# Mixer output projection: last tile and its post-norm split into token halves, with the sample-state updates and PE warm-up rescheduled

A Trainium2 kernel in raw Bass, reviewed for correctness before it was run.

## The reference

~~~python
import jax, jax.numpy as jnp
from jax import lax
import numpy as np
D_MODEL = 1024
BATCH = 1
SEQ = 512
DEPTH = 2
DEC_BATCH = 8
DEC_SEQ = 4
PAST_LEN = 4096
PAGE_SIZE = 128
MIX_WIDTH = D_MODEL
H_GLA = 4
DV_GLA = (MIX_WIDTH // 2) // H_GLA
DK_GLA = DV_GLA // 2
GATE_RANK = 16
GATE_TEMP = 16.0
H_RET = 4
DK_RET = (MIX_WIDTH // 2) // H_RET
DV_RET = DK_RET
D_FF = ((8 * D_MODEL // 3 + 127) // 128) * 128
CHUNK = 64
ROPE_BASE = 10000.0
EPS = 1e-6
PROJ_SIZES = (H_GLA * DK_GLA, H_GLA * DK_GLA, H_GLA * DV_GLA, H_GLA * DV_GLA, GATE_RANK,
              H_RET * DK_RET, H_RET * DK_RET, H_RET * DV_RET, H_RET * DV_RET)
PROJ_COLS = sum(PROJ_SIZES)
kernel_name = "hymba_gla_retnet_macaron_step"
def rmsnorm(x, g):
    xf = x.astype(jnp.float32)
    y = xf * lax.rsqrt(jnp.mean(xf * xf, axis=-1, keepdims=True) + EPS)
    return (y * g.astype(jnp.float32)).astype(x.dtype)
def swiglu(x, w_gu, w_down):
    gate, up = jnp.split(x @ w_gu, 2, axis=-1)
    return (jax.nn.silu(gate) * up) @ w_down
def head_rmsnorm(o, g, dtype):
    B, T, H, dv = o.shape
    y = o * lax.rsqrt(jnp.mean(o * o, axis=-1, keepdims=True) + EPS)
    return (y.reshape(B, T, H * dv) * g.astype(jnp.float32)).astype(dtype)
def rotary(x, pos):
    half = x.shape[-1] // 2
    inv_freq = ROPE_BASE ** (-jnp.arange(half, dtype=jnp.float32) / half)
    ang = pos[:, None] * inv_freq[None, :]
    cos = jnp.cos(ang)[None, :, None, :]
    sin = jnp.sin(ang)[None, :, None, :]
    x1, x2 = x[..., :half], x[..., half:]
    return jnp.concatenate([x1 * cos - x2 * sin, x1 * sin + x2 * cos], axis=-1)
def to_chunks(x):
    B, T, H, d = x.shape
    n = -(-T // CHUNK)
    x = jnp.pad(x, ((0, 0), (0, n * CHUNK - T), (0, 0), (0, 0)))
    return x.reshape(B, n, CHUNK, H, d).transpose(1, 0, 3, 2, 4)
def from_chunks(o, T):
    n, B, H, C, d = o.shape
    return o.transpose(1, 0, 3, 2, 4).reshape(B, n * C, H, d)[:, :T]
def causal_mask():
    return jnp.tril(jnp.ones((CHUNK, CHUNK), dtype=bool))
def gla_chunk(S, inp):
    q, k, v, lg = inp
    b = jnp.cumsum(lg, axis=2)
    o_inter = jnp.einsum('bhtk,bhkv->bhtv', q * jnp.exp(b), S)
    diff = b[:, :, :, None, :] - b[:, :, None, :, :]
    decay = jnp.exp(jnp.where(causal_mask()[:, :, None], diff, -jnp.inf))
    A = jnp.einsum('bhtk,bhsk,bhtsk->bhts', q, k, decay)
    o = o_inter + jnp.einsum('bhts,bhsv->bhtv', A, v)
    b_last = b[:, :, -1:, :]
    S_new = jnp.exp(b_last[:, :, 0, :])[..., None] * S + jnp.einsum('bhsk,bhsv->bhkv', k * jnp.exp(b_last - b), v)
    return S_new, o
def ret_chunk(S, inp):
    q, k, v, lg = inp
    b = jnp.cumsum(lg[..., 0], axis=2)
    o_inter = jnp.exp(b)[..., None] * jnp.einsum('bhtk,bhkv->bhtv', q, S)
    D = jnp.exp(jnp.where(causal_mask(), b[:, :, :, None] - b[:, :, None, :], -jnp.inf))
    A = jnp.einsum('bhtk,bhsk->bhts', q, k) * D
    o = o_inter + jnp.einsum('bhts,bhsv->bhtv', A, v)
    b_last = b[:, :, -1:]
    S_new = jnp.exp(b_last[:, :, 0])[..., None, None] * S + jnp.einsum('bhsk,bhsv->bhkv', k * jnp.exp(b_last - b)[..., None], v)
    return S_new, o
def chunked_scan(step, S0, q, k, v, lg):
    T = q.shape[1]
    xs = tuple(to_chunks(a.astype(jnp.float32)) for a in (q, k, v, lg))
    S, o = lax.scan(step, S0.astype(jnp.float32), xs)
    return from_chunks(o, T), S
def mixer(h, pos, w_in, w_a2, b_a, gn_gla, gn_ret, w_out, s_gla, s_ret):
    B, T, _ = h.shape
    proj = h @ w_in
    offs, acc = [], 0
    for s in PROJ_SIZES[:-1]:
        acc += s
        offs.append(acc)
    q_a, k_a, v_a, g_a, a_lo, q_r, k_r, v_r, g_r = jnp.split(proj, offs, axis=-1)
    qa = q_a.reshape(B, T, H_GLA, DK_GLA) * (DK_GLA ** -0.5)
    ka = k_a.reshape(B, T, H_GLA, DK_GLA)
    va = v_a.reshape(B, T, H_GLA, DV_GLA)
    lg_a = jax.nn.log_sigmoid((a_lo @ w_a2 + b_a).astype(jnp.float32)).reshape(B, T, H_GLA, DK_GLA) / GATE_TEMP
    o_a, S_a = chunked_scan(gla_chunk, s_gla, qa, ka, va, lg_a)
    o_a = head_rmsnorm(o_a, gn_gla, h.dtype) * jax.nn.silu(g_a)
    qr = rotary(q_r.reshape(B, T, H_RET, DK_RET).astype(jnp.float32), pos)
    kr = rotary(k_r.reshape(B, T, H_RET, DK_RET).astype(jnp.float32), pos) * (DK_RET ** -0.5)
    vr = v_r.reshape(B, T, H_RET, DV_RET)
    log_gamma = jnp.log1p(-jnp.exp2(-5.0 - jnp.arange(H_RET, dtype=jnp.float32)))
    lg_r = jnp.broadcast_to(log_gamma[None, None, :, None], (B, T, H_RET, 1))
    o_r, S_r = chunked_scan(ret_chunk, s_ret, qr, kr, vr, lg_r)
    o_r = head_rmsnorm(o_r, gn_ret, h.dtype) * jax.nn.silu(g_r)
    out = jnp.concatenate([o_a, o_r], axis=-1) @ w_out
    return out, S_a.astype(s_gla.dtype), S_r.astype(s_ret.dtype)
def trunk(x, pos, s_gla, s_ret, norm_g, w1_gu, w1_down, w2_gu, w2_down,
          w_in, w_a2, b_a, gn_gla, gn_ret, w_out):
    new_gla, new_ret = [], []
    for l in range(DEPTH):
        n = norm_g[l]
        x = x + 0.5 * rmsnorm(swiglu(rmsnorm(x, n[0]), w1_gu[l], w1_down[l]), n[1])
        m, S_a, S_r = mixer(rmsnorm(x, n[2]), pos, w_in[l], w_a2[l], b_a[l], gn_gla[l], gn_ret[l], w_out[l],
                            s_gla[l], s_ret[l])
        x = x + rmsnorm(m, n[3])
        x = x + 0.5 * rmsnorm(swiglu(rmsnorm(x, n[4]), w2_gu[l], w2_down[l]), n[5])
        new_gla.append(S_a)
        new_ret.append(S_r)
    return x, jnp.stack(new_gla), jnp.stack(new_ret)
def setup_inputs(seed: int = 0) -> dict:
    key = jax.random.key(seed)
    ks = jax.random.split(key, 16)
    f = jnp.float32
    nrm = lambda k, shape, s: jax.random.normal(k, shape, f) * s
    return {
        "x_prompt": nrm(ks[0], (BATCH, SEQ, D_MODEL), 1.0),
        "x_sample": nrm(ks[1], (DEC_BATCH, DEC_SEQ, D_MODEL), 1.0),
        "state_gla": nrm(ks[2], (DEPTH, DEC_BATCH, H_GLA, DK_GLA, DV_GLA), 2.0),
        "state_ret": nrm(ks[3], (DEPTH, DEC_BATCH, H_RET, DK_RET, DV_RET), 2.0),
        "norm_g": 1.0 + nrm(ks[4], (DEPTH, 6, D_MODEL), 0.05),
        "w1_gu": nrm(ks[5], (DEPTH, D_MODEL, 2 * D_FF), D_MODEL ** -0.5),
        "w1_down": nrm(ks[6], (DEPTH, D_FF, D_MODEL), D_FF ** -0.5),
        "w2_gu": nrm(ks[7], (DEPTH, D_MODEL, 2 * D_FF), D_MODEL ** -0.5),
        "w2_down": nrm(ks[8], (DEPTH, D_FF, D_MODEL), D_FF ** -0.5),
        "w_in": nrm(ks[9], (DEPTH, D_MODEL, PROJ_COLS), D_MODEL ** -0.5),
        "w_a2": nrm(ks[10], (DEPTH, GATE_RANK, H_GLA * DK_GLA), GATE_RANK ** -0.5),
        "b_a": nrm(ks[11], (DEPTH, H_GLA * DK_GLA), 0.1),
        "gn_gla": 1.0 + nrm(ks[12], (DEPTH, H_GLA * DV_GLA), 0.05),
        "gn_ret": 1.0 + nrm(ks[13], (DEPTH, H_RET * DV_RET), 0.05),
        "w_out": nrm(ks[14], (DEPTH, MIX_WIDTH, D_MODEL), MIX_WIDTH ** -0.5),
    }
def reference(x_prompt, x_sample, state_gla, state_ret, norm_g, w1_gu, w1_down, w2_gu, w2_down,
              w_in, w_a2, b_a, gn_gla, gn_ret, w_out):
    params = (norm_g, w1_gu, w1_down, w2_gu, w2_down, w_in, w_a2, b_a, gn_gla, gn_ret, w_out)
    B, T, _ = x_prompt.shape
    zero_gla = jnp.zeros((DEPTH, B, H_GLA, DK_GLA, DV_GLA), x_prompt.dtype)
    zero_ret = jnp.zeros((DEPTH, B, H_RET, DK_RET, DV_RET), x_prompt.dtype)
    pos_p = jnp.arange(T, dtype=jnp.float32)
    y_prompt, gla_p, ret_p = trunk(x_prompt, pos_p, zero_gla, zero_ret, *params)
    Ts = x_sample.shape[1]
    pos_s = PAST_LEN + jnp.arange(Ts, dtype=jnp.float32)
    y_sample, gla_s, ret_s = trunk(x_sample, pos_s, state_gla, state_ret, *params)
    return (y_prompt, y_sample, gla_p, ret_p, gla_s, ret_s)
_drawn_inputs = setup_inputs
def setup_inputs(seed=0):
    import zlib
    import numpy as np
    out = dict(_drawn_inputs(seed))
    spreads = {}
    factors = {}
    for name, (base, spread) in spreads.items():
        noise = np.random.default_rng([zlib.crc32(name.encode()), seed]).standard_normal(out[name].shape)
        drawn = base * np.exp(spread * noise) if base else spread * noise
        out[name] = __import__('jax').numpy.asarray(drawn.astype(out[name].dtype))
    for name, factor in factors.items():
        out[name] = (out[name] * factor).astype(out[name].dtype)
    return out
~~~

## The kernel before

This version passed the check below.

Parts that the change does not touch are left out, as marked.

~~~python
from contextlib import ExitStack
import concourse.bass as bass
from concourse import mybir
F32 = mybir.dt.float32
F32R = mybir.dt.float32r
U8 = mybir.dt.uint8
ALU = mybir.AluOpType
ACT = mybir.ActivationFunctionType
AX = mybir.AxisListType
P = 128
EPS = 1e-6
LN_EXP = "natural_log_exp_and_others"
GATE_TEMP = 16.0
SPLIT_SLOTS = 4
UNITS = 4
UNIT_KT = 8
CH = 128
LEVELS = (64, 32, 16, 8, 4, 2, 1)
X_PARTS = 4
class Signal:
    def __init__(self, sem, per_layer):
        self.sem, self.per = sem, per_layer
# ... lines 23 to 32 left out
def trunk_kernel(nc, x_prompt, x_sample, state_gla, state_ret, norm_g, w1_gu, w1_down, w2_gu, w2_down,
                 w_in, w_a2, b_a, gn_gla, gn_ret, w_out, consts, masks,
                 y_prompt, y_sample, gla_p, ret_p, gla_s, ret_s, gammas):
    DEPTH, NS, HG, DKG, DV = state_gla.shape
    HR, DKR = state_ret.shape[2:4]
    TP, D = x_prompt.shape[1:]
    DS = x_sample.shape[1]
    TS = NS * DS
    T = TP + TS
    HALF = T // 2
    TA = 2 * CH
    TOK = (slice(0, TA), slice(TA, T))
    KD = D // P
    KP = KD // 2
    FF = w1_down.shape[1]
    KF = FF // P
    GR = w_a2.shape[1]
    NCH = TP // CH
    HA = HG + HR
    QT = HG * DKG // P
    NN = norm_g.shape[1]
    DOWN_KT = [(KF + UNITS - 1 - u) // UNITS for u in range(UNITS)]
    FULL_KT = [KD] * UNITS
    HELD_UNITS = (0, 1, 2)
    HELD = sum(DOWN_KT[u] for u in HELD_UNITS)
    cc, _ = const_layout(HR, T, TS, NS)
    V_GLA = DEPTH * NN * KD
    V_RET = V_GLA + DEPTH * HG
    V_BA = V_RET + DEPTH * HR
    NV = V_BA + DEPTH * QT
    GLA_V = 2 * HG * DKG
    GLA_G = GLA_V + HG * DV
    A_LO = GLA_G + HG * DV
    RET_Q = A_LO + GR
    RET_K = RET_Q + HR * DKR
    RET_V = RET_K + HR * DKR
    RET_G = RET_V + HR * DV
    IN_GROUPS = (("qk_a", 0), ("q_r", RET_Q), ("k_r", RET_K), ("v_a", GLA_V), ("v_r", RET_V),
                 ("g_a", GLA_G), ("g_r", RET_G))
    NIN = 1 + UNITS * len(IN_GROUPS)
    UP_GROUPS, DOWN_GROUPS, OUT_GROUPS = KF // 2, KD, KD // UNITS
    UP = (0, UP_GROUPS + DOWN_GROUPS + len(IN_GROUPS) + OUT_GROUPS)
    DOWN = (UP[0] + UP_GROUPS, UP[1] + UP_GROUPS)
    WIN = DOWN[0] + DOWN_GROUPS
    WOUT = WIN + len(IN_GROUPS)
    GROUPS = DOWN[1] + DOWN_GROUPS
    NL = len(LEVELS)
    SCAN_SLOT = 5
    STEPS = ["q", "k"] + list(range(NL))
    STEP_SLOTS = [6, 8, 10, 12, 14, 15, 16, 17, 18, 19]
    DIFF_SLOT = dict(zip(STEP_SLOTS, STEPS))
    PROD_SLOT = dict(zip(STEP_SLOTS[1:], STEPS))
    SCORE_SLOT = {t + 1: s for t, s in PROD_SLOT.items() if s not in ("q", "k")}
    SCORE_SLOT.update({21: NL, 22: NL + 1})
    TAKE_SLOT = {t + 1: n for t, n in SCORE_SLOT.items()}
    DIAG_SLOT = STEP_SLOTS[-1] + 1
    ROT0 = 1 + UNITS
    V_LAST = 5 * UNITS
    G0 = V_LAST + 1
    S = NCH
    QUADS = P // TS
    KR, KG = HR * P, QT * P
    IN_ORDER = (1, 2, 3, 0) + tuple(range(4, NIN))
    IN_BANK = [6, 0, 2, 4] + [2 * (t % 2) for t in range(4, NIN)]
    IN_SLOT_STEPS = {23: ("turn", 0), 24: ("scores", 0), 25: ("out", 0), 26: ("turn", 1)}
    HALF_STEPS = {"out": ("squares", "root"), "scores": ("scores", "state")}
    TURN_BANKS = (7, 4, 5)
    WARM_UP, WARM_NORM = 7, 2
    assert NCH == 4
    BANK0 = (4, 4, 0, 4, 0)
    BACK_BANKS = ((2, 3), (5, 7), (1, 3), (5, 7), (1, 3))
    BACK_S_AT = 6
    UPDATE_ORDER = tuple(range(HG, HA)) + tuple(range(HG))
    with ExitStack() as ctx:
        def sb(name, shape, dt=F32):
            return ctx.enter_context(nc.sbuf_tensor(name, shape, dt))
        def sem(name):
            return ctx.enter_context(nc.semaphore(name))
        def sig(name, per_layer):
            return Signal(sem(name), per_layer)
        def overlay(*tensors):
            out = []
            with ExitStack() as place:
                for name, shape, dt in tensors:
                    out.append(place.enter_context(nc.sbuf_tensor(name, shape, dt)))
            return out
        x = sb("x", [P, KD, T])
        raw = sb("raw", [P, UNITS, UNIT_KT, P])
        w_hi = sb("w_hi", [P, SPLIT_SLOTS, UNIT_KT // 2, P], F32R)
        w_lo = sb("w_lo", [P, SPLIT_SLOTS, UNIT_KT // 2, P], F32R)
        cst = sb("cst", [P, consts.shape[1]])
        msk = sb("msk", [P, masks.shape[1]], U8)
# ... lines 125 to 136 left out
        ret_state, gla_state, v_gla_s, v_split, k_split = overlay(
            ("ret_state", [P, HR, NS, DV], F32), ("gla_state", [P, QT, NS, DV], F32),
            ("v_gla_s", [TS, HG, P], F32), ("v_split", [P, HA, P], F32R),
            ("k_split", [P, HR * P + QT * P], F32R))
        _, v_spread, k_spread = overlay(
# ... lines 142 to 173 left out
        QW = NS * TS
# ... lines 175 to 178 left out
        ps = ctx.enter_context(nc.psum_tensor("ps", [P, 8, 512], F32))
# ... lines 180 to 183 left out
        def bank_part(bank, a):
            return ps[:, bank, 512 - TA:512] if a == 0 else ps[:, bank + 1, 0:T - TA]
        def c(name, parts=P):
            a, b = cc[name]
            return cst[0:parts, a:b]
        ident, ones, eps = c("ident"), c("ones"), c("eps")
        cos, sin = c("cos"), c("sin")
# ... lines 191 to 193 left out
            return vecs[:, bass.ds(l * (NN * KD) + ((2 * q + 1) * KD + k), 1)]
        tables_spread = sem("tables_spread")
        tables_loaded, masks_loaded, x_loaded = sem("tables_loaded"), sem("masks_loaded"), [sem(f"x_loaded{i}") for i in range(X_PARTS)]
        loaded, vec_turned, vec_ready = sem("loaded"), sem("vec_turned"), sem("vec_ready")
        raw_ready = [sem(f"raw_ready{i}") for i in range(UNITS)]
        units_issued, mask_begun, sample_begun = sem("units_issued"), sem("mask_begun"), sem("sample_begun")
        hi_split = sem("hi_split")
        split_ready = [sem(f"split_ready{i}") for i in range(SPLIT_SLOTS)]
        split_used = [sem(f"split_used{i}") for i in range(SPLIT_SLOTS)]
        x_turned = sem("x_turned")
        s_zeroed = sem("s_zeroed")
        w_a2_loaded, a_loaded = sem("w_a2_loaded"), sem("a_loaded")
        a_high, a_split, a_done = sig("a_high", 1), sig("a_split", 1), sig("a_done", 1)
        xh_ready, xs_ready = sig("xh_ready", 3 * 2 * KD), sig("xs_ready", 3 * 2 * KD)
        xsq_ready, xsq_step, pre_sum = sig("xsq_ready", 3 * KP), sig("xsq_step", 3 * KP), sig("pre_sum", 3)
        part_done, held_used = sig("part_done", 2), sig("held_used", 2 * len(HELD_UNITS))
        pre_log, pre_ready = sig("pre_log", 3), sig("pre_ready", 3)
        y_sq, y_read = sig("y_sq", 3 * (KD + 1)), sig("y_read", 3 * (KD + 1))
        acc_step = sig("acc_step", 3 * (KD - 2))
        post_sum, post_log, post_ready = sig("post_sum", 3 * 2), sig("post_log", 3 * 2), sig("post_ready", 3 * 2)
        x_ready = sig("x_ready", 3 * 2 * KP)
        y_scaled = sig("y_scaled", 3 * 2 * KP)
        gate_scaled, up_scaled = sig("gate_scaled", 2 * KF), sig("up_scaled", 2 * KF)
        gate_silu, h_prod = sig("gate_silu", 2 * KF), sig("h_prod", 2 * KF)
        hh_ready, h_ready = sig("hh_ready", 2 * KF), sig("h_ready", 2 * KF)
        in_read = sig("in_read", NIN)
        z_ready, z_abs, z_min = sig("z_ready", 1), sig("z_abs", 1), sig("z_min", 1)
        z_exp, z_ln, log_gate, b_ready = sig("z_exp", 1), sig("z_ln", 1), sig("log_gate", 1), sig("b_ready", 1)
        swapped, rot_parts, rotated = sig("swapped", 2 * HR), sig("rot_parts", 2 * HR), sig("rotated", 2 * HR)
        silu_done = sig("silu_done", HA)
        diff_ready, exp_ready, prod_ready = sig("diff_ready", NL + 1), sig("exp_ready", NL + 2), sig("prod_ready", NL + 2)
        diag_prod = sig("diag_prod", 1)
        scores_ready, scores_taken, a_zeroed = sig("scores_ready", NL + 2), sig("scores_taken", NL + 2), sig("a_zeroed", 1)
        NSTEP = NCH + 1
# ... lines 228 to 237 left out
        v_high, v_low = sig("v_high", 2), sig("v_low", 2)
        v_masked, s_delta, s_updated = sig("v_masked", HA), sig("s_delta", HA), sig("s_updated", HA)
        states_stored, states_loaded = sem("states_stored"), sem("states_loaded")
        oh_ready, ol_ready = sig("oh_ready", 3 * HA), sig("ol_ready", 3 * HA)
        y_turned, y_copied, y_copied_dve = sem("y_turned"), sem("y_copied"), sem("y_copied_dve")
        stored = sem("stored")
# ... lines 244 to 246 left out
        CONV = (slice(0, TA), slice(TA, TP), slice(TP, T))
        def head_gain(l, h):
            return vecs[:, bass.ds(l * HG + ((V_GLA if h < HG else V_RET - HG) + h), 1)]
        def wait(eng, signal, l, i):
            eng.wait_ge(signal.sem, signal.at(l, i))
        def split_slot(u, half):
            return 2 * (u % 2) + half
        def half_units(kt):
            return (0, 0, (kt + 1) // 2), (1, (kt + 1) // 2, kt // 2)
        UNIT_ORDER = tuple((u, half) for u in range(UNITS) for half in range(2))
        PAIR_ORDER = ((0, 0), (1, 0), (0, 1), (1, 1)) + UNIT_ORDER[4:]
        def wait_unit(eng, g, u):
            eng.wait_ge(split_used[split_slot(u, 1)], 2 * g + (u // 2 + 2))
        def wait_in_tile(eng, l, t):
            wait_unit(eng, l * GROUPS + (WIN + (t - 1) // UNITS), (t - 1) % UNITS)
        def y_buf(q):
            return y_out if q == 1 else y
        held_ends = [sum(DOWN_KT[:u + 1]) * 2 * P for u in HELD_UNITS]
        needs = [min(n for n, end in enumerate(held_ends) if end >= min((k + 1) * T, held_ends[-1])) for k in range(KD)]
        HELD_PLACE = {k: n for k, n in enumerate(needs) if k == 0 or n != needs[k - 1]}
        STATS_BEHIND = {(l, q): (l, 0) if q else (l - 1, 2) for l in range(DEPTH) for q in range(2) if l or q}
        def wait_x(eng, l, q, a, k):
            if l == 0 and q == 0:
                eng.wait_ge(x_ready.sem, k + 2)
            else:
                eng.wait_ge(x_ready.sem, X0 + (l * 3 + q - 1) * 2 * KP + a * KP + k // 2 + 1)
        def weight_place(u, half, k0, n, keep):
            if keep:
                at = sum(DOWN_KT[:u]) + k0
                return held[:, at:at + n, 0, :], held[:, at:at + n, 1, :]
            s = split_slot(u, half)
            return w_hi[:, s, 0:n, :], w_lo[:, s, 0:n, :]
        def ahead_of_wait(eng):
            eng.wait_ge(loaded, LOADS)
        YD = KD // 2
        W = YD * P
        X0 = KD + 1
        STATE_DMAS = (3 + QT + HR) * 16
        STATE_LOADS = (QT + HR) * 16
        LOADS = 6 * 16
        @block.sync
        def _(sp):
            sp.dma_start(cst[:, 0:cc["cos"][0]], consts[:, 0:cc["cos"][0]]).then_inc(loaded, 16)
            for i in range(X_PARTS):
                cols = slice(i * D // X_PARTS, (i + 1) * D // X_PARTS)
                sp.dma_start(x_tok[:, 0:NCH, cols], x_prompt[0, :, cols].rearrange("(c p) d -> p c d", p=P))\
                    .then_inc(x_loaded[i], 16)
            def unit(g, u, rows, kt):
                sp.wait_ge(split_ready[split_slot(u, 1)], 2 * g + (u // 2 + 1))
                sp.sem_inc(units_issued, 1)
                sp.dma_start(raw[:, u, 0:kt, :], rows.rearrange("(k p) m -> p k m", p=P)).then_inc(raw_ready[u], 16)
            def k_parts(g, w, l, cols, kts):
                k0 = 0
                for u in range(UNITS):
                    unit(g, u, w[l, k0 * P:(k0 + kts[u]) * P, cols], kts[u])
                    k0 += kts[u]
            def ffn(l, f, w_gu, w_down):
# ... lines 304 to 337 left out
        def _(pool):
            for s in range(SPLIT_SLOTS):
                pool.sem_inc(split_ready[s], 2)
            pool.wait_ge(loaded, LOADS)
            def group(g, kts, order=UNIT_ORDER, keep=()):
                for i, (u, half) in enumerate(order):
                    _, k0, n = half_units(kts[u])[half]
                    hi, lo = weight_place(u, half, k0, n, u in keep)
                    pool.wait_ge(hi_split, g * (2 * UNITS) + (i + 1))
                    pool.tensor_tensor(lo, raw[:, u, k0:k0 + n, :], hi.bitcast(F32), ALU.subtract)\
                        .then_inc(split_ready[split_slot(u, half)], 1)
            def spread_sample(l):
                wait(pool, in_read, l, NIN - 1)
# ... lines 351 to 390 left out
        def _(pe):
            for s in range(SPLIT_SLOTS):
                pe.sem_inc(split_used[s], 1)
            def wait_split(g, u, half):
                pe.wait_ge(split_ready[split_slot(u, half)], 2 * g + (u // 2 + 3))
            def products(wh, wl, hi, lo, kx, bank, start, stop, parts=(0, 1)):
                for n, (w, v) in enumerate(((wh, hi), (wh, lo), (wl, hi))):
                    for a in parts:
                        mm = pe.matmul(bank_part(bank, a), w, v[:, kx, TOK[a]], start=(start and n == 0),
                                       stop=(stop and n == 2))
                return mm
            def unit(g, u, kt, hi, lo, k0, bank, first, last, before_k=None, halves=(0, 1)):
                for half, h0, n in half_units(kt):
                    if half not in halves:
# ... lines 405 to 407 left out
                    for k in range(n):
                        if before_k:
                            before_k(k0 + h0 + k)
                        mm = products(w_hi[:, s, k, :], w_lo[:, s, k, :], hi, lo, k0 + h0 + k, bank, first and h0 + k == 0, last and h0 + k == kt - 1)
                    mm.then_inc(split_used[s], 1)
            def keep_clock_up(n):
                for _ in range(n):
                    pe.matmul(ps[:, 6, 0:2 * P], ones, cst[:, 0:2 * P], start=True, stop=True)
            def pre_stats(l, q):
                wait(pe, xsq_step, l, q * KP + KP - 1)
                for a in range(2):
                    mm = pe.matmul(bank_part(6, a), ones, x_sq[:, 0, TOK[a]], start=True, stop=True)
                mm.then_inc(pre_sum.sem, 1)
            def up_chunk(g, par):
                for j in range(2):
                    unit(g, 2 * par + j, KD, xs_hi, xs_lo, 0, 4 * par + 2 * j, True, True)
            def first_pair(l, q, g0):
                for a in range(2):
                    for half, k0, n in half_units(KD):
                        if a == 0:
                            for j in range(2):
                                wait_split(g0, j, half)
                        for k in range(n):
                            wait(pe, xs_ready, l, (q * 2 + a) * KD + k0 + k)
                            for j in range(2):
                                s = split_slot(j, half)
                                mm = products(w_hi[:, s, k, :], w_lo[:, s, k, :], xs_hi, xs_lo, k0 + k, 2 * j,
                                              k0 + k == 0, k0 + k == KD - 1, parts=(a,))
                                if a == 1 and k == n - 1:
                                    mm.then_inc(split_used[s], 1)
                            if a == 0 and k0 + k == 1 and (l, q) in STATS_BEHIND:
                                post_stats(*STATS_BEHIND[l, q], 1)
            def ffn(l, f):
                g0 = l * GROUPS + UP[f]
                if l == 0 or f == 1:
                    keep_clock_up(WARM_UP)
                first_pair(l, 2 * f, g0)
                unit(g0, 2, KD, xs_hi, xs_lo, 0, 4, True, True)
                pre_stats(l, 2 * f)
                wait(pe, pre_log, l, 2 * f)
                unit(g0, 3, KD, xs_hi, xs_lo, 0, 6, True, True)
                with pe.Fori(1, UP_GROUPS) as i:
                    for par in range(2):
                        pe.wait_ge(up_scaled.sem, l * up_scaled.per + i * 2 + (f * KF + par - 1))
                        up_chunk(g0 + i, par)
                wait(pe, up_scaled, l, f * KF + KF - 2)
                def down_tile(m, par, before_k=None):
                    k0 = 0
                    for u in range(UNITS):
                        unit(l * GROUPS + DOWN[f] + m, u, DOWN_KT[u], h_hi, h_lo, k0, 2 * par, u == 0, u == UNITS - 1,
                             before_k=before_k)
                        k0 += DOWN_KT[u]
                down_tile(0, 0, before_k=lambda k: wait(pe, h_ready, l, f * KF + k))
                down_tile(1, 1)
                with pe.Fori(1, DOWN_GROUPS // 2 - 1) as i:
                    for par in range(2):
                        pe.wait_ge(y_read.sem, l * y_read.per + i * 2 + (2 * f * (KD + 1) + par - 1))
                        down_tile(i * 2 + par, par)
                wait(pe, y_read, l, 2 * f * (KD + 1) + KD - 4)
                down_tile(KD - 2, 0)
                wait(pe, y_read, l, 2 * f * (KD + 1) + KD - 3)
                last_down_tile(l, f)
            def last_down_tile(l, f):
                g = l * GROUPS + DOWN[f] + KD - 1
                starts = [sum(DOWN_KT[:u]) for u in range(UNITS)]
                for a, order in ((0, (0, 1, 2, 3)), (1, (3, 0, 1, 2))):
                    for u in order:
                        for half, h0, n in half_units(DOWN_KT[u]):
                            s = split_slot(u, half)
                            if a == 0:
                                wait_split(g, u, half)
                            wh, wl = weight_place(u, half, h0, n, u in HELD_UNITS)
                            for k in range(n):
# ... lines 481 to 483 left out
                                if k == n - 1 and a == (0 if u in HELD_UNITS else 1):
                                    mm.then_inc(split_used[s], 1)
                        if a == 1 and u in HELD_UNITS:
                            mm.then_inc(held_used.sem, 1)
                        if a == 1 and u == order[0]:
                            post_stats(l, 2 * f, 0)
                    if a == 0:
                        mm.then_inc(part_done.sem, 1)
            def post_stats(l, q, a):
                wait(pe, acc_step, l, q * (KD - 2) + KD - 3)
                pe.matmul(bank_part(4, a), ones, acc[:, TOK[a]], start=True, stop=False)
# ... lines 495 to 644 left out
            def out_sample(l, heads):
# ... lines 646 to 668 left out
                if heads[-1] == HA - 1:
                    mm.then_inc(o_ready.sem, 1)
            def sample_delta(l, i):
                h = UPDATE_ORDER[i]
                wait(pe, v_masked, l, i)
# ... lines 674 to 692 left out
            def mixing_tail(l):
# ... lines 694 to 707 left out
                out_sample(l, (2, 3))
                for h in range(HG, HA):
                    out_sample(l, (h,))
            def first_out_pair(l):
                g = l * GROUPS + WOUT
                for half, k0, n in half_units(KD):
                    for j in range(2):
                        wait_split(g, j, half)
                    for k in range(n):
                        if k0 + k == BACK_S_AT:
                            back(l, S)
                        wait(pe, ol_ready, l, k0 + k)
                        for j in range(2):
                            s = split_slot(j, half)
                            products(w_hi[:, s, k, :], w_lo[:, s, k, :], o_hi, o_lo, k0 + k, 4 + 2 * j, k0 + k == 0,
                                     k0 + k == KD - 1, parts=(0,))
                for j in range(2):
                    for half, k0, n in half_units(KD):
                        s = split_slot(j, half)
                        for k in range(n):
                            wait(pe, ol_ready, l, 2 * HA + k0 + k)
                            mm = products(w_hi[:, s, k, :], w_lo[:, s, k, :], o_hi, o_lo, k0 + k, 4 + 2 * j, k0 + k == 0,
                                          k0 + k == KD - 1, parts=(1,))
                        mm.then_inc(split_used[s], 1)
            def out_projection(l):
                first_out_pair(l)
                sample_delta(l, 0)
                sample_delta(l, 1)
                for m in range(2, KD):
                    wait(pe, y_read, l, (KD + 1) + m - 2)
                    unit(l * GROUPS + (WOUT + m // UNITS), m % UNITS, KD, o_hi, o_lo, 0, 4 + 2 * (m % 2), True, True)
                    for i in range(m, m + 1) if m < KD - 2 else range(HA - 2, HA) if m == KD - 2 else ():
                        sample_delta(l, i)
                wait(pe, y_read, l, (KD + 1) + KD - 2)
                for a in range(2):
                    post_stats(l, 1, a)
                keep_clock_up(WARM_NORM)
            pe.wait_ge(loaded, LOADS)
            pe.transpose(ps[:, 5, 0:NV], vec_rows[0:NV, :], ident[0:NV, 0:NV]).then_inc(vec_turned, 1)
            for d in range(KD):
                mm = pe.transpose(ps[:, 4, d * TS:(d + 1) * TS], x_tok[0:TS, NCH, d * P:(d + 1) * P], ident[0:TS, 0:TS])
            mm.then_inc(x_turned, 1)
            for d in range(KD):
                if d % (KD // X_PARTS) == 0:
                    pe.wait_ge(x_loaded[d // (KD // X_PARTS)], 16)
                if d == 2:
                    pe.wait_ge(vec_ready, 1)
                else:
                    pe.wait_ge(x_ready.sem, max(d - 1, 1))
                for c_ in range(NCH):
                    mm = pe.transpose(ps[:, TURN_BANKS[d % 3], c_ * P:(c_ + 1) * P], x_tok[:, c_, d * P:(d + 1) * P], ident)
                mm.then_inc(x_turned, 1)
            for l in range(DEPTH):
                ffn(l, 0)
                first_pair(l, 1, l * GROUPS + WIN)
                in_tile(l, 3)
                pre_stats(l, 1)
# ... lines 765 to 788 left out
            for a in range(2):
                if a:
                    wait(pe, post_log, DEPTH - 1, 5)
                else:
                    wait(pe, y_read, DEPTH - 1, 3 * (KD + 1) - 1)
                for d in range(KD):
                    wait_x(pe, DEPTH, 0, a, d)
                    for c_ in range(2 * a, 2 * a + 2):
                        mm = pe.transpose(ps[:, 2 * c_ + d // YD, d % YD * P:(d % YD + 1) * P],
# ... lines 798 to 805 left out
        def _(act):
# ... lines 807 to 812 left out
            def root(dst, src, i, log_sig, ready_sig, l):
                act.activation(dst, src, ACT.Ln, bias=eps, scale=1.0 / D).then_inc(log_sig.sem, 1)
                wait(act, log_sig, l, i)
                act.activation(dst, dst, ACT.Exp, scale=-0.5).then_inc(ready_sig.sem, 1)
            def post_root(l, q, a):
                wait(act, post_sum, l, 2 * q + a)
                root(acc[:, TOK[a]], bank_part(4, a), 2 * q + a, post_log, post_ready, l)
            def split_high(g, u, kts, halves_of=(0, 1), keep=False):
                for half in halves_of:
# ... lines 822 to 824 left out
                    if not keep:
                        act.wait_ge(split_used[split_slot(u, half)], 2 * g + (u // 2 + 1))
                    hi, _ = weight_place(u, half, k0, n, keep)
                    act.activation(hi, raw[:, u, k0:k0 + n, :], ACT.Copy).then_inc(hi_split, 1)
# ... lines 829 to 869 left out
            def up(l, f):
# ... lines 871 to 873 left out
                up_pair(l, f, UP_GROUPS - 1, DOWN_KT)
            def first_units(l, q, units):
                if q == 2 and l == DEPTH - 1:
                    return
# ... lines 878 to 884 left out
            def split_behind(l, q, g0, m):
# ... lines 886 to 889 left out
                elif m + 2 < KD:
                    split_high(g0 + (m + 2) // UNITS, (m + 2) % UNITS, FULL_KT)
            def evict(l, q, m, cols=slice(0, T)):
                tile = pair((2 if q == 1 else 0) + m % 2)[:, cols]
                if m >= 2:
                    wait(act, acc_step, l, q * (KD - 2) + max(m - 2, 1) - 1)
                act.activation(sq[:, m % 2, cols], tile, ACT.Square).then_inc(y_sq.sem, 1)
                act.activation(y_buf(q)[:, m, cols], tile, ACT.Copy, scale=post_gain(l, q, m))\
                    .then_inc(y_read.sem, 1)
            def post_norm(l, q, g0, last_unit, after_tile=None):
                if q != 1:
                    act.preload_act_table_set(LN_EXP)
                if q == 0:
                    act.wait_ge(a_loaded, l * 16 + 16)
                    act.activation(a_w[:, :, 0:GR], a_raw[:, :, :], ACT.Copy).then_inc(a_high.sem, 1)
                for m in range(KD - 1):
                    split_before(l, q, g0, m)
                    wait_unit(act, *last_unit(g0, m))
                    evict(l, q, m)
                    split_behind(l, q, g0, m)
                    if after_tile:
                        after_tile(l, m)
                if q == 1:
                    first_units(l, q, UNIT_ORDER[0:3])
                    wait_unit(act, *last_unit(g0, KD - 1))
                    for a in range(2):
                        evict(l, q, KD - 1, TOK[a])
                    first_units(l, q, UNIT_ORDER[3:4])
                    after_tile(l, KD - 1)
                    for a in range(2):
                        post_root(l, q, a)
                    return
                first_units(l, q, UNIT_ORDER[0:2])
                wait(act, part_done, l, q // 2)
                evict(l, q, KD - 1, TOK[0])
                first_units(l, q, UNIT_ORDER[2:4])
                post_root(l, q, 0)
                last = q == 2 and l == DEPTH - 1
                if not last:
                    for k in range(KD // 2):
                        pre_high(l + q // 2, (q + 1) % 3, 0, k)
                wait(act, held_used, l, (q // 2 + 1) * len(HELD_UNITS) - 1)
                evict(l, q, KD - 1, TOK[1])
                if last:
                    post_root(l, q, 1)
            down_unit = lambda g0, m: (g0 + m, UNITS - 1)
            out_unit = lambda g0, m: (g0 + m // UNITS, m % UNITS)
# ... lines 937 to 987 left out
                last = NCH - 1
                wait(act, state_ready, l, last)
                for p in range(2):
                    act.dma_start(gla_p[l, 0].rearrange("(q p) k v -> p k q v", p=2)[p],
                                  s_gla[p * DKG:(p + 1) * DKG, last % 2, p, :, :]).then_inc(states_stored, 16)
                act.dma_start(ret_p[l, 0].rearrange("h k v -> k h v"), s_ret[:, last % 2, :, :])\
                    .then_inc(states_stored, 16)
            def high_outputs(l, part):
                if part == 0:
                    wait(act, first_gated, l, 0)
                wait(act, o_gated, l, (0, NCH - 2, S - 1)[part])
                for h in range(HA):
                    act.activation(o_hi[:, h, CONV[part]], v_t[:, h, CONV[part]], ACT.Copy, scale=head_gain(l, h))\
                        .then_inc(oh_ready.sem, 1)
            def store_behind(l, m):
                for i in range(m - 1, m if m < KD - 1 else HA):
                    if i >= 0:
                        store_sample_state(l, i)
            def store_sample_state(l, i):
                h = UPDATE_ORDER[i]
                if h >= HG:
                    wait(act, s_updated, l, i)
                    act.dma_start(ret_s[l, :, h - HG].rearrange("b k v -> k b v"), ret_state[:, h - HG, :, :])\
                        .then_inc(states_stored, 16)
                elif h % 2:
                    wait(act, s_updated, l, i)
                    act.dma_start(gla_s[l, :, h - 1:h + 1].rearrange("b p k v -> (p k) b v"),
                                  gla_state[:, h // 2, :, :]).then_inc(states_stored, 16)
            act.preload_act_table_set(LN_EXP)
            act.dma_start(x_tok[0:TS, NCH, :], x_sample.rearrange("b t d -> (b t) d")).then_inc(loaded, 16)
            for row, v in ((0, norm_g.rearrange("l n (k p) -> (l n k) p", p=P)),
                           (V_GLA, gn_gla.rearrange("l (k p) -> (l k) p", p=P)),
                           (V_RET, gn_ret.rearrange("l (k p) -> (l k) p", p=P)),
# ... lines 1021 to 1024 left out
            act.wait_ge(vec_ready, 1)
            for l in range(DEPTH):
                for n in (1, 5):
                    g = vecs[:, (l * NN + n) * KD:(l * NN + n + 1) * KD]
                    act.activation(g, g, ACT.Copy, scale=0.5).then_inc(vec_ready, 1)
            for l in range(DEPTH):
                pre_norm(l, 0, 4 if l else 0)
                up(l, 0)
                post_norm(l, 0, l * GROUPS + DOWN[0], down_unit)
                pre_norm(l, 1, 4)
                for t in range(UNITS + 1, SCAN_SLOT + 2):
# ... lines 1036 to 1100 left out
            act.activation(y_tok[0:TS, NCH, 0:W], ps[0:TS, 0, :], ACT.Copy).then_inc(y_copied, 1)
            act.wait_ge(states_stored, DEPTH * STATE_DMAS)
        @block.vector
        def _(dve):
# ... lines 1105 to 1118 left out
            def up(l, f):
                with dve.Fori(0, UP_GROUPS) as i:
                    for par in range(2):
                        at = l * gate_scaled.per + i * 2 + (f * KF + par + 1)
                        wait(dve, pre_ready, l, 2 * f)
                        wait_unit(dve, l * GROUPS + UP[f] + i, 2 * par + 1)
                        dve.tensor_tensor(tmp[:, 0, :], pair(2 * par), rstd_pre[:, :], ALU.mult)\
                           .then_inc(gate_scaled.sem, 1)
# ... lines 1127 to 1144 left out
            def residual(l, q, pre=None):
# ... lines 1146 to 1148 left out
                for a in range(2):
# ... lines 1150 to 1155 left out
                    def add_y(j):
                        wait(dve, y_scaled, l, (2 * q + a) * KP + j)
                        xj = x[:, 2 * j:2 * j + 2, TOK[a]]
                        dve.tensor_tensor(xj, xj, y_buf(q)[:, 2 * j:2 * j + 2, TOK[a]], ALU.add).then_inc(x_ready.sem, 1)
                    for j in (0, 2):
                        scale_y(j)
# ... lines 1162 to 1197 left out
            def exponents(l, s):
# ... lines 1199 to 1213 left out
                dve.tensor_tensor(e[:, :, :, 1, :], b[:, :, :, 1, :], ref, ALU.subtract).then_inc(diff_ready.sem, 1)
            def products(l, s):
                queries, keys = qk_a[:, 0:QT, :], qk_a[:, QT:2 * QT, :]
                j = STEPS.index(s)
# ... lines 1218 to 1353 left out
            def gate_outputs(l, c_):
                t0, n = c_ * CH, TS if c_ == S else CH
                wait(dve, silu_done, l, HA - 1)
                if c_ == 0:
                    wait(dve, first_copied, l, 0)
# ... lines 1359 to 1369 left out
            def low_outputs(l, part):
                for h in range(HA):
                    wait(dve, oh_ready, l, part * HA + h)
                    dve.scalar_tensor_tensor(out=o_lo[:, h, CONV[part]], in0=v_t[:, h, CONV[part]], scalar=head_gain(l, h),
                                             in1=o_hi[:, h, CONV[part]].bitcast(F32), op0=ALU.mult, op1=ALU.subtract)\
# ... lines 1375 to 1434 left out
            for l in range(DEPTH):
# ... lines 1436 to 1439 left out
                for t in IN_ORDER:
# ... lines 1441 to 1480 left out
                    if t in IN_SLOT_STEPS:
                        kind, c_ = IN_SLOT_STEPS[t]
                        for part in HALF_STEPS.get(kind, (kind,)):
                            dve_step(l, part, c_)
                dve_step(l, "back", 1)
# ... lines 1486 to 1501 left out
                low_keys(l)
                dve_step(l, "back", 3)
                low_outputs(l, 0)
                mask_values(l, 0)
                low_outputs(l, 1)
                dve_step(l, "squares", S)
                dve_step(l, "root", S)
                dve_step(l, "back", S)
                low_outputs(l, 2)
                mask_values(l, 1)
                for i in range(2):
                    update_sample_state(l, i)
                    mask_values(l, i + 2)
                for m in range(KD):
                    add_squares(l, 1, m)
                    for i in range(m, m + 1) if 2 <= m < KD - 2 else range(HA - 2, HA) if m == KD - 2 else ():
                        update_sample_state(l, i)
                        if i + 2 < HA:
                            mask_values(l, i + 2)
                residual(l, 1, pre=(l, 2))
                up(l, 1)
                for m in range(KD):
                    add_squares(l, 2, m)
                residual(l, 2, pre=(l + 1, 0) if l + 1 < DEPTH else None)
            dve.wait_ge(y_turned, 4)
            for c_ in range(NCH // 2, NCH):
                dve.tensor_copy(y_tok[:, c_, W:2 * W], ps[:, 2 * c_ + 1, :]).then_inc(y_copied_dve, 1)
            dve.wait_ge(y_turned, 5)
            dve.tensor_copy(y_tok[0:TS, NCH, W:2 * W], ps[0:TS, 2, :]).then_inc(y_copied_dve, 1)
_INS = ["x_prompt", "x_sample", "state_gla", "state_ret", "norm_g", "w1_gu", "w1_down", "w2_gu", "w2_down",
        "w_in", "w_a2", "b_a", "gn_gla", "gn_ret", "w_out"]
PAST_LEN = 4096
ROPE_BASE = 10000.0
def _tables(np, HR, DKR, TP, NS, DS):
    TS = NS * DS
    T = TP + TS
# ... lines 1538 to 1546 left out
    pos = np.concatenate([np.arange(TP), np.tile(PAST_LEN + np.arange(DS), NS)]).astype(np.float32)
# ... lines 1548 to 1573 left out
def kernel(**inputs):
# ... lines 1575 to 1581 left out
    DEPTH, NS, HG, DKG, DV = given["state_gla"].shape
    HR, DKR = given["state_ret"].shape[2:4]
    B, TP, D = given["x_prompt"].shape
    DS = given["x_sample"].shape[1]
    given["consts"], given["masks"], gammas = _tables(_np, HR, DKR, TP, NS, DS)
    for name, a in given.items():
        arrays[f"in_{name}_dram"] = a
        args.append(nc.dram_tensor(f"in_{name}_dram", a.shape, _mybir.dt.from_np(a.dtype), kind="ExternalInput").ap())
    outs = [(B, TP, D), (NS, DS, D), (DEPTH, B, HG, DKG, DV), (DEPTH, B, HR, DKR, DV),
            (DEPTH, NS, HG, DKG, DV), (DEPTH, NS, HR, DKR, DV)]
    for i, shape in enumerate(outs):
        args.append(nc.dram_tensor(f"out_{i}_dram", shape, F32, kind="ExternalOutput").ap())
# ... lines 1594 to 1597 left out
~~~

## The change

The last tile of the output projection is now computed one token half at a time, as the last down-projection tile already is. The activation engine can then evict and normalise the first half while the PE still multiplies the second. The second half's sum of squares moves behind the first products of the following up-projection through `STATS_BEHIND`. Sample-state deltas 3 to 6 move one slot earlier under a shared `DELTAS_BEHIND` table, and one shorter warm-up burst replaces two.

~~~diff
--- before.py
+++ after.py
@@ -96,13 +96,14 @@
     IN_BANK = [6, 0, 2, 4] + [2 * (t % 2) for t in range(4, NIN)]
     IN_SLOT_STEPS = {23: ("turn", 0), 24: ("scores", 0), 25: ("out", 0), 26: ("turn", 1)}
     HALF_STEPS = {"out": ("squares", "root"), "scores": ("scores", "state")}
     TURN_BANKS = (7, 4, 5)
-    WARM_UP, WARM_NORM = 7, 2
+    WARM_UP, WARM_OUT = 7, 5
     assert NCH == 4
     BANK0 = (4, 4, 0, 4, 0)
     BACK_BANKS = ((2, 3), (5, 7), (1, 3), (5, 7), (1, 3))
     BACK_S_AT = 6
+    DELTAS_BEHIND = {1: (0, 1), 2: (2, 3), 3: (4,), 4: (5,), 5: (6,), 6: (7,)}
     UPDATE_ORDER = tuple(range(HG, HA)) + tuple(range(HG))
     with ExitStack() as ctx:
         def sb(name, shape, dt=F32):
             return ctx.enter_context(nc.sbuf_tensor(name, shape, dt))
@@ -205,8 +206,9 @@
         w_a2_loaded, a_loaded = sem("w_a2_loaded"), sem("a_loaded")
         a_high, a_split, a_done = sig("a_high", 1), sig("a_split", 1), sig("a_done", 1)
         xh_ready, xs_ready = sig("xh_ready", 3 * 2 * KD), sig("xs_ready", 3 * 2 * KD)
         xsq_ready, xsq_step, pre_sum = sig("xsq_ready", 3 * KP), sig("xsq_step", 3 * KP), sig("pre_sum", 3)
+        out_part_done = sig("out_part_done", 1)
         part_done, held_used = sig("part_done", 2), sig("held_used", 2 * len(HELD_UNITS))
         pre_log, pre_ready = sig("pre_log", 3), sig("pre_ready", 3)
         y_sq, y_read = sig("y_sq", 3 * (KD + 1)), sig("y_read", 3 * (KD + 1))
         acc_step = sig("acc_step", 3 * (KD - 2))
@@ -263,9 +265,9 @@
             return y_out if q == 1 else y
         held_ends = [sum(DOWN_KT[:u + 1]) * 2 * P for u in HELD_UNITS]
         needs = [min(n for n, end in enumerate(held_ends) if end >= min((k + 1) * T, held_ends[-1])) for k in range(KD)]
         HELD_PLACE = {k: n for k, n in enumerate(needs) if k == 0 or n != needs[k - 1]}
-        STATS_BEHIND = {(l, q): (l, 0) if q else (l - 1, 2) for l in range(DEPTH) for q in range(2) if l or q}
+        STATS_BEHIND = {(l, q): (l, q - 1) if q else (l - 1, 2) for l in range(DEPTH) for q in range(3) if l or q}
         def wait_x(eng, l, q, a, k):
             if l == 0 and q == 0:
                 eng.wait_ge(x_ready.sem, k + 2)
             else:
@@ -439,9 +441,9 @@
                                 post_stats(*STATS_BEHIND[l, q], 1)
             def ffn(l, f):
                 g0 = l * GROUPS + UP[f]
                 if l == 0 or f == 1:
-                    keep_clock_up(WARM_UP)
+                    keep_clock_up(WARM_OUT if f else WARM_UP)
                 first_pair(l, 2 * f, g0)
                 unit(g0, 2, KD, xs_hi, xs_lo, 0, 4, True, True)
                 pre_stats(l, 2 * f)
                 wait(pe, pre_log, l, 2 * f)
@@ -730,19 +732,33 @@
                                           k0 + k == KD - 1, parts=(1,))
                         mm.then_inc(split_used[s], 1)
             def out_projection(l):
                 first_out_pair(l)
-                sample_delta(l, 0)
-                sample_delta(l, 1)
-                for m in range(2, KD):
-                    wait(pe, y_read, l, (KD + 1) + m - 2)
-                    unit(l * GROUPS + (WOUT + m // UNITS), m % UNITS, KD, o_hi, o_lo, 0, 4 + 2 * (m % 2), True, True)
-                    for i in range(m, m + 1) if m < KD - 2 else range(HA - 2, HA) if m == KD - 2 else ():
+                for m in range(1, KD - 1):
+                    if m > 1:
+                        wait(pe, y_read, l, (KD + 1) + m - 2)
+                        unit(l * GROUPS + (WOUT + m // UNITS), m % UNITS, KD, o_hi, o_lo, 0, 4 + 2 * (m % 2), True, True)
+                    for i in DELTAS_BEHIND[m]:
                         sample_delta(l, i)
-                wait(pe, y_read, l, (KD + 1) + KD - 2)
+                wait(pe, y_read, l, (KD + 1) + KD - 3)
+                last_out_tile(l)
+            def last_out_tile(l):
+                g, u = l * GROUPS + (WOUT + (KD - 1) // UNITS), (KD - 1) % UNITS
                 for a in range(2):
-                    post_stats(l, 1, a)
-                keep_clock_up(WARM_NORM)
+                    for half, k0, n in half_units(KD):
+                        s = split_slot(u, half)
+                        if a == 0:
+                            wait_split(g, u, half)
+                        for k in range(n):
+                            mm = products(w_hi[:, s, k, :], w_lo[:, s, k, :], o_hi, o_lo, k0 + k, 6, k0 + k == 0,
+                                          k0 + k == KD - 1, parts=(a,))
+                        if a == 1:
+                            mm.then_inc(split_used[s], 1)
+                            if half == 0:
+                                wait(pe, y_read, l, (KD + 1) + KD - 2)
+                                post_stats(l, 1, 0)
+                    if a == 0:
+                        mm.then_inc(out_part_done.sem, 1)
             pe.wait_ge(loaded, LOADS)
             pe.transpose(ps[:, 5, 0:NV], vec_rows[0:NV, :], ident[0:NV, 0:NV]).then_inc(vec_turned, 1)
             for d in range(KD):
                 mm = pe.transpose(ps[:, 4, d * TS:(d + 1) * TS], x_tok[0:TS, NCH, d * P:(d + 1) * P], ident[0:TS, 0:TS])
@@ -909,16 +925,17 @@
                     split_behind(l, q, g0, m)
                     if after_tile:
                         after_tile(l, m)
                 if q == 1:
-                    first_units(l, q, UNIT_ORDER[0:3])
+                    first_units(l, q, UNIT_ORDER[0:2])
+                    after_tile(l, KD - 1)
+                    wait(act, out_part_done, l, 0)
+                    evict(l, q, KD - 1, TOK[0])
+                    post_root(l, q, 0)
+                    first_units(l, q, UNIT_ORDER[2:3])
                     wait_unit(act, *last_unit(g0, KD - 1))
-                    for a in range(2):
-                        evict(l, q, KD - 1, TOK[a])
+                    evict(l, q, KD - 1, TOK[1])
                     first_units(l, q, UNIT_ORDER[3:4])
-                    after_tile(l, KD - 1)
-                    for a in range(2):
-                        post_root(l, q, a)
                     return
                 first_units(l, q, UNIT_ORDER[0:2])
                 wait(act, part_done, l, q // 2)
                 evict(l, q, KD - 1, TOK[0])
@@ -999,11 +1016,10 @@
                 for h in range(HA):
                     act.activation(o_hi[:, h, CONV[part]], v_t[:, h, CONV[part]], ACT.Copy, scale=head_gain(l, h))\
                         .then_inc(oh_ready.sem, 1)
             def store_behind(l, m):
-                for i in range(m - 1, m if m < KD - 1 else HA):
-                    if i >= 0:
-                        store_sample_state(l, i)
+                for i in DELTAS_BEHIND.get(m - 1, ()):
+                    store_sample_state(l, i)
             def store_sample_state(l, i):
                 h = UPDATE_ORDER[i]
                 if h >= HG:
                     wait(act, s_updated, l, i)
@@ -1513,9 +1529,9 @@
                     update_sample_state(l, i)
                     mask_values(l, i + 2)
                 for m in range(KD):
                     add_squares(l, 1, m)
-                    for i in range(m, m + 1) if 2 <= m < KD - 2 else range(HA - 2, HA) if m == KD - 2 else ():
+                    for i in DELTAS_BEHIND.get(m, ()) if m > 1 else ():
                         update_sample_state(l, i)
                         if i + 2 < HA:
                             mask_values(l, i + 2)
                 residual(l, 1, pre=(l, 2))
~~~

## The check

The check is the build for the chip, then a run in the instruction-level simulator with its race detector on. The run must end, and the outputs must be finite and agree with the reference within bounds. The ways it can end:

A. it passes
B. a data race: two accesses to the same memory (SBUF, PSUM or DRAM) that nothing orders, a PSUM bank conflict among them
C. a semaphore race: a wait that different increments can meet, or an increment or clear that is not ordered with a wait and can change what the wait sees
D. deadlock or hang: instructions wait on each other for ever, whether the build finds the cycle, the simulator stops, or the run times out
E. NaN or inf turns up in an output or on the way
F. wrong values: finite, but they differ from the reference by more than the check allows
G. a read of memory that was never written or still holds another tile's data, or an access out of bounds
H. the build refuses the kernel: no space, an operand or instruction that the hardware rules do not allow, or a check of the builder such as low-precision accumulation
I. the chip stops the program with an error

## The review, before the run

Numbers used: KD = 8, HA = 8, T = 544, TA = 256. `bank_part(6, 0)` is bank 6 columns 256:512, and `bank_part(6, 1)` is bank 7 columns 0:288.

**PSUM banks 6 and 7 (least trusted).** Tile 7 lies in this pair. After `out_part_done`, ACT runs `evict(l, q, KD - 1, TOK[0])`. Its Square reads bank 6 and raises `y_sq`; its Copy then reads bank 6 again and raises `y_read`.

The PE meanwhile writes half 1 into bank 7, which is safe. Inside that half it waits for `y_read` of tile 6 (index 9+6) and calls `post_stats(l, 1, 0)`. The visible part waits on `acc_step`. The hidden rest needs `sq`, so it presumably waits on `y_sq` of half 0, index 9+7.

The PE then runs the remaining k = 4..7 with no wait, since `wait_split` is called only for a == 0. Next it enters `ffn(l, 1)` and `keep_clock_up(WARM_OUT)`, which writes `ps[:, 6, 0:2 * P]`. No visible PE wait covers `y_read` index 9+7, so nothing orders the Copy's read of bank 6 against the warm-up's write.

The old code closed this. Both `post_stats` calls came before any warm-up. The second needed the Square of half 1, which ACT runs after the Copy of half 0. Moving `post_stats(l, 1, 1)` into `first_pair` removes that edge.

The bytes differ (0:256 against 256:512), but bank and partitions are the same. The Trainium skill's PSUM page says two engines on one bank and quadrant must be kept apart even at disjoint columns. The roughly twelve matmuls in between make real overlap unlikely. A detector working by ordering at bank granularity reports it anyway; one working by bytes or by simulated time would not.

**Banks 4 and 5.** Tile 6 is fully read before `post_stats` 0 writes bank 4 (`(KD + 1) + KD - 2`). `post_stats` 1 writes bank 5. `unit(g0, 2, ...)` rewrites both only after the a = 1 `xs_ready` waits, which depend on `post_root` of half 1. Safe.

**Banks 0–3.** `first_pair` needs `xs_ready`, which DVE produces after its last state update. Safe.

**Split slots.** `last_out_tile` raises each of slots 2 and 3 once, under a == 1, the same count as `unit`. `UNIT_ORDER[0:2]` needs slots 0 and 1, freed by tile 6. (1,0) needs slot 2 and comes after `post_root` 0; (1,1) comes after the whole tile. The hi order stays (0,0), (0,1), (1,0), (1,1). No cycle.

**`out_part_done`.** One increment and one wait per layer. `y_sq` and `y_read` still total KD+1 per norm.

**Deltas.** PE and DVE keep the order 0..7. At m = 2, deltas 2 and 3 need masks made after updates 0 and 1, which DVE performs before its m loop. Delta 4 at m = 3 needs update 2, which follows tile 2's squares. Delta 7 follows tile 6, and `after_tile(l, 7)` waits only for update 7, before `out_part_done`. `store_behind` covers every i once, so the state DMA counts hold.

**`post_root` of half 1.** It has left `post_norm`, so the hidden `pre_norm` must call it through `STATS_BEHIND`. It must also come after `pre_high` of k = 0 and 1, because the PE reaches `post_stats(l, 1, 1)` only after k = 1. For q = 2 no `pre_high` runs in advance in `post_norm`, unlike the other norms. If `pre_norm` opens with `post_root`, the engines deadlock. The shared dictionary argues for correct wiring, but no visible line proves it.

**Buffers.** `post_root` 0 writes `acc[:, TOK[0]]` after `post_sum`; the later matmul reads `acc[:, TOK[1]]`. `sq[:, 1]` is not rewritten until the next norm. ACT passes `wait_unit` for the last tile before any `pre_high`, so an overlay of `xs_hi` on `o_hi` would be safe. The first residual half touches only TOK[0] of `x` and `y_out`.

**Numerics and shapes.** The products and accumulation order per half are unchanged, and `start` and `stop` apply to separate banks.

Chances: A 36%, B 43%, C 2%, D 12%, E 1%, F 2%, G 1%, H 2%, I 1%.

Forecast: B

## The result

The version failed with a data race.

~~~text
PsumBankConflict: PSUM bank conflict (core 0): PE WRITE(ps) and the earlier Activation READ(ps) both use PSUM bank 6, partitions 0-31, and nothing orders them: the earlier instruction is Activation instruction #478 and engine PE is only synchronized with Activation instructions through #477. Two engines may not access one 2048-byte PSUM bank within the same 32-partition quadrant at the same time, reads included and whether or not their bytes overlap (here partitions 0-127 on Activation and 0-127 on PE): the bank is one single-ported RAM per partition and the hardware does not arbitrate. On trn2 the NEFF runs to completion and NRT reports TRAINIUM_NC_ERROR_TYPE_PSUM_COLLISION (NRT_EXEC_COMPLETED_WITH_ERR, code 1004), a colliding read can return corrupted data and a colliding Activation or DVE write is mostly dropped; measured for every pairing of a PE write, an Activation read or write and a DVE read or write in one block, clean across quadrants and across banks. Order the two with a semaphore wait, or put them on different banks. (neuron-cc's scheduler fences such pairs, in a pass concourse does not run; Tile serializes the accesses to each PSUM bank.)
Prior Instruction I-12419 : ACT Activation out=[dt.float32@y_out_set+3808:[[4352, 128], [1, 256]]] in=[dt.float32@ps_set+3328:[[4096, 128], [1, 256]], 0, dt.float32@vecs_set+31:[[116, 128], [1, 1]], 0] func=ActivationFunctionType.Copy  update:S[y_read]++1
Current Instruction I-5118 :  PE Matmult out=[dt.float32@ps_set+3072:[[4096, 128], [1, 256]]] in=[dt.float32@cst_set:[[3057, 128], [1, 256]], dt.float32@cst_set+128:[[3057, 128], [1, 128]]] start_tensor_calc=True stop_tensor_calc=True tile_size=(128, 128) tile_position=(0, 0) 
~~~

## The repair

A later version passed the same check. Against the failing version:

~~~diff
--- before.py
+++ after.py
@@ -406,21 +406,21 @@
                     if half not in halves:
                         continue
                     s = split_slot(u, half)
                     wait_split(g, u, half)
                     for k in range(n):
                         if before_k:
                             before_k(k0 + h0 + k)
                         mm = products(w_hi[:, s, k, :], w_lo[:, s, k, :], hi, lo, k0 + h0 + k, bank, first and h0 + k == 0, last and h0 + k == kt - 1)
                     mm.then_inc(split_used[s], 1)
-            def keep_clock_up(n):
+            def keep_clock_up(n, bank):
                 for _ in range(n):
-                    pe.matmul(ps[:, 6, 0:2 * P], ones, cst[:, 0:2 * P], start=True, stop=True)
+                    pe.matmul(ps[:, bank, 0:2 * P], ones, cst[:, 0:2 * P], start=True, stop=True)
             def pre_stats(l, q):
                 wait(pe, xsq_step, l, q * KP + KP - 1)
                 for a in range(2):
                     mm = pe.matmul(bank_part(6, a), ones, x_sq[:, 0, TOK[a]], start=True, stop=True)
                 mm.then_inc(pre_sum.sem, 1)
             def up_chunk(g, par):
                 for j in range(2):
                     unit(g, 2 * par + j, KD, xs_hi, xs_lo, 0, 4 * par + 2 * j, True, True)
             def first_pair(l, q, g0):
@@ -435,20 +435,23 @@
                                 s = split_slot(j, half)
                                 mm = products(w_hi[:, s, k, :], w_lo[:, s, k, :], xs_hi, xs_lo, k0 + k, 2 * j,
                                               k0 + k == 0, k0 + k == KD - 1, parts=(a,))
                                 if a == 1 and k == n - 1:
                                     mm.then_inc(split_used[s], 1)
                             if a == 0 and k0 + k == 1 and (l, q) in STATS_BEHIND:
                                 post_stats(*STATS_BEHIND[l, q], 1)
             def ffn(l, f):
                 g0 = l * GROUPS + UP[f]
-                if l == 0 or f == 1:
-                    keep_clock_up(WARM_OUT if f else WARM_UP)
+                if f == 1:
+                    wait(pe, s_updated, l, HA - 1)
+                    keep_clock_up(WARM_OUT, 0)
+                elif l == 0:
+                    keep_clock_up(WARM_UP, 6)
                 first_pair(l, 2 * f, g0)
                 unit(g0, 2, KD, xs_hi, xs_lo, 0, 4, True, True)
                 pre_stats(l, 2 * f)
                 wait(pe, pre_log, l, 2 * f)
                 unit(g0, 3, KD, xs_hi, xs_lo, 0, 6, True, True)
                 with pe.Fori(1, UP_GROUPS) as i:
                     for par in range(2):
                         pe.wait_ge(up_scaled.sem, l * up_scaled.per + i * 2 + (f * KF + par - 1))
                         up_chunk(g0 + i, par)
~~~

## Why

**The pair.** In the tool message the earlier instruction is an ACT Copy that reads `ps_set+3328` for 256 columns. 3328 = 6·512 + 256, so this is bank 6, columns 256:512, which is `bank_part(6, 0)`.

Its output is `y_out_set+3808`, and 3808 = 7·544, so it writes tile 7, tokens 0:256. Its scale is `vecs_set+31`, which is l·48 + 3·8 + 7 with l = 0 and q = 1. It is therefore the second activation of `evict(l, q, KD - 1, TOK[0])` in layer 0.

The later instruction is a PE matmul from `cst` into `ps_set+3072`. 3072 = 6·512, so it is bank 6, columns 0:256. That is `pe.matmul(ps[:, 6, 0:2 * P], ones, cst[:, 0:2 * P], start=True, stop=True)` in `keep_clock_up`. In code order, the first such call after that tile is `keep_clock_up(WARM_OUT if f else WARM_UP)` in `ffn(0, 1)`.

**Order of events.**
1. The PE finishes half 0 of the last output tile and raises `out_part_done`.
2. ACT passes `wait(act, out_part_done, l, 0)`. It issues the Square of half 0, which raises `y_sq`, and then the Copy, which raises `y_read`. Both read bank 6.
3. The PE multiplies the first weight half for token half 1 into bank 7. It then waits for `y_read` index 9+6 (tile 6) and calls `post_stats(l, 1, 0)`.
4. The PE issues the last 4·3 = 12 matmuls of token half 1. They carry no wait, because `wait_split` runs only under `if a == 0`.
5. The PE enters `ffn` and writes bank 6.

The Copy raises `y_read` index 9+7 = 16, and the PE waits for no index above 15 before the warm-up. The tool says the PE is synchronised through ACT #477, while the Copy is #478. The Square stands directly before the Copy in `evict`. So #477 fits a wait on that Square's `y_sq` inside the omitted part of `post_stats`.

**Why the old version passed.** It ran `post_stats` for both halves before the next warm-up. By the same inference, the call for half 1 needed the Square of half 1, which ACT issues after the Copy of half 0. The change moved that call into `first_pair`, behind the warm-up, through the new `STATS_BEHIND` entries. The edge that had covered the Copy went with it.

**The repair.** The line that removes the reported pair is `keep_clock_up(WARM_OUT, 0)`, together with the new `bank` argument. The warm-up no longer touches bank 6. The next visible PE writes to bank 6 come after `first_pair`, whose `post_stats(l, 1, 1)` needs the Square of half 1 and so lies behind the Copy.

`wait(pe, s_updated, l, HA - 1)` does not order the Copy. DVE raises the last `s_updated` after `add_squares(l, 1, 6)`, before it handles tile 7 at all. Its likely purpose is to keep the warm-up out of bank 0 until DVE has read the last state delta. The body of `sample_delta` is left out, so its banks are an inference.

The `elif l == 0` branch keeps the old first warm-up on bank 6 with `WARM_UP`, and has no part in the fault. The new tile split and `DELTAS_BEHIND` stay as they were.

This is a cure, not a way round the check: the two accesses now use different banks. A wait on `y_read` index `(KD + 1) + KD - 1` before a warm-up left in bank 6 should also order the pair (not run).

**Not settled.** The evidence does not show the rest of `post_stats`. It also does not show whether the two accesses ever overlapped in time.

## On a chip

It can do harm: the Trainium skill's PSUM page says a PE write and an ACT read in one bank and quadrant collide when they overlap in time, even at disjoint columns, without arbitration; the run then ends with status 1004 and the read can return wrong data, here the first token half of the last tile of `y_out`. Nothing shown says that the two would overlap in time on a chip, since the Copy must still be running after twelve more matmuls, but nothing in the code prevents it.

## The review in hindsight

The review forecast B and named the exact pair: the Copy of `evict(l, q, KD - 1, TOK[0])` in bank 6 against the warm-up write of `keep_clock_up(WARM_OUT)`.

The deciding step was to treat Square and Copy as two separate reads with two separate signals. It then asked which PE wait covers the second: "No visible PE wait covers `y_read` index 9+7". It also found where the old ordering came from, the second `post_stats` call, and saw that moving that call removed the edge. The tool's #477 against #478 matches this.

One real flaw is the weight left on a pass. It wrote that "one working by bytes or by simulated time would not" report the pair. Yet it had just cited the rule that disjoint columns of one bank and quadrant still conflict, so a check of bank conflicts should not have been expected to go by bytes.

The deadlock suspicion over `post_root` of half 1 rested on left-out lines. The repair that passed adds nothing for it.

## What to carry to other kernels

When a wait or a call that contains one is moved later, list every access it ordered by program order on the other engine, not only the value it names. Where one engine reads a PSUM tile twice, a wait on the first read's signal does not cover the second. Check filler work such as warm-up matmuls like any other PSUM write: by bank and 32-partition quadrant, not by columns, and against the last access of every other engine that uses the bank. If a filler moves to another bank, order it against the last accesses of that bank too.
